# A change to a kernel

A Trainium2 kernel in Tile. Each change is traced through the code before it is run; then its result is given, and at the end why.

## The inputs

From the reference program:

~~~python
D_MODEL = 1024
BATCH = 1
SEQ = 512
DEPTH = 2
SSM_HEAD_DIM = 64
SSM_HEADS = D_MODEL // SSM_HEAD_DIM
SSM_WIDTH = SSM_HEADS * SSM_HEAD_DIM
SSM_GROUPS = 2
SSM_STATE = 128
SSM_CONV = 7
SSM_CHUNK = 128
ATTN_HEAD_DIM = 64
ATTN_HEADS = D_MODEL // ATTN_HEAD_DIM
ATTN_KV_HEADS = ATTN_HEADS // 4
ATTN_WIDTH = ATTN_HEADS * ATTN_HEAD_DIM
KV_WIDTH = ATTN_KV_HEADS * ATTN_HEAD_DIM
WINDOW = 128
ATTN_BLOCK = 128
KEY_SPAN = ATTN_BLOCK + 2 * WINDOW
REL_BUCKETS = 32
REL_MAX_DIST = 128
MIX_WIDTH = SSM_WIDTH + ATTN_WIDTH
D_FF = 256 * ((8 * D_MODEL // 3 + 255) // 256)
FFN_CONV = 3
NORM_EPS = 1e-6
BC_WIDTH = SSM_GROUPS * SSM_STATE
CONV_CH = SSM_WIDTH + 2 * BC_WIDTH
Z_END = SSM_WIDTH
XBC_END = Z_END + CONV_CH
DT_END = XBC_END + 2 * SSM_HEADS
Q_END = DT_END + ATTN_WIDTH
K_END = Q_END + KV_WIDTH
IN_COLS = K_END + KV_WIDTH
kernel_name = "hymba_ssd_swa_convffn_encoder"
_drawn_inputs = setup_inputs
def setup_inputs(seed: int = 0) -> dict:
    key = jax.random.key(seed)
    ks = jax.random.split(key, 20)
    f32 = jnp.float32
    def nrm(k, shape, scale):
        return jax.random.normal(k, shape, f32) * scale
    dt0 = jnp.exp(jax.random.uniform(ks[6], (DEPTH, 2, SSM_HEADS), f32,
                                     math.log(1e-3), math.log(1e-1)))
    return {
        "x": nrm(ks[0], (BATCH, SEQ, D_MODEL), 1.0),
        "rel_bias": nrm(ks[1], (REL_BUCKETS, ATTN_HEADS), 0.5),
        "norm1_w": 1.0 + nrm(ks[2], (DEPTH, D_MODEL), 0.05),
        "w_in": nrm(ks[3], (DEPTH, D_MODEL, IN_COLS), D_MODEL ** -0.5),
        "conv_w": nrm(ks[4], (DEPTH, SSM_CONV, CONV_CH), SSM_CONV ** -0.5),
        "conv_b": nrm(ks[5], (DEPTH, CONV_CH), 0.01),
        "dt_bias": dt0 + jnp.log(-jnp.expm1(-dt0)),
        "a_log": jnp.log(jax.random.uniform(ks[7], (DEPTH, 2, SSM_HEADS), f32, 1.0, 16.0)),
        "d_skip": 1.0 + nrm(ks[8], (DEPTH, SSM_HEADS), 0.1),
        "ssm_norm_w": 1.0 + nrm(ks[9], (DEPTH, SSM_WIDTH), 0.05),
        "attn_sink": nrm(ks[10], (DEPTH, ATTN_HEADS), 0.5),
        "w_out": nrm(ks[11], (DEPTH, MIX_WIDTH, D_MODEL), MIX_WIDTH ** -0.5),
        "norm2_w": 1.0 + nrm(ks[12], (DEPTH, D_MODEL), 0.05),
        "w_up": nrm(ks[13], (DEPTH, D_MODEL, 2 * D_FF), D_MODEL ** -0.5),
        "ffn_conv_w": nrm(ks[14], (DEPTH, FFN_CONV, D_FF), FFN_CONV ** -0.5),
        "ffn_conv_b": nrm(ks[15], (DEPTH, D_FF), 0.01),
        "w_down": nrm(ks[16], (DEPTH, D_FF, D_MODEL), D_FF ** -0.5),
        "final_norm_w": 1.0 + nrm(ks[17], (D_MODEL,), 0.05),
    }
def setup_inputs(seed=0):
    import zlib
    import numpy as np
    out = dict(_drawn_inputs(seed))
    spreads = {}
    factors = {'conv_b': 3.829, 'attn_sink': 8.0, 'ffn_conv_b': 8.0}
    for name, (base, spread) in spreads.items():
        noise = np.random.default_rng([zlib.crc32(name.encode()), seed]).standard_normal(out[name].shape)
        drawn = base * np.exp(spread * noise) if base else spread * noise
        out[name] = __import__('jax').numpy.asarray(drawn.astype(out[name].dtype))
    for name, factor in factors.items():
        out[name] = (out[name] * factor).astype(out[name].dtype)
    return out
~~~

## The kernel

This version passes the check below. Parts that the changes do not touch are left out, as marked.

~~~python
from contextlib import ExitStack
import concourse.bass as bass
import concourse.tile as tile
from concourse import mybir
from concourse._compat import with_exitstack
F32 = mybir.dt.float32
F32R = mybir.dt.float32r
AF = mybir.ActivationFunctionType
ALU = mybir.AluOpType
PSUM = bass.MemoryType.PSUM
DRAM = bass.MemoryType.DRAM
P = 128
L = 512
NT = L // P
D = 1024
KT = D // P
DEPTH = 2
GROUPS = 2
GH = 8
HD = 64
SSM_W = 1024
X0 = 1024
# ... lines 23 to 28 left out
NKV = 4
FF = 2816
FT = FF // P
SPAN = 384
NEG = -1.0e30
EPS = 1e-6
LAG = 2
TAIL = 3
WBUF = 3
RBUF = 3
RATE_A = 1.2
RATE_S = 1.4
# ... lines 41 to 64 left out
):
    nc = tc.nc
    mm, turn128 = nc.tensor.matmul, nc.tensor.transpose
    V, S, G = nc.vector, nc.scalar, nc.gpsimd
    def f(ap):
        return ap.bitcast(F32)
    def pool(name, **kw):
        return tc.tile_pool(name=name, **kw)
    cp = ctx.enter_context(pool("const", bufs=1))
    rawp = ctx.enter_context(pool("raw", bufs=RBUF))
    wp = ctx.enter_context(pool("wsplit", bufs=WBUF))
    tp = ctx.enter_context(pool("acts", bufs=9))
    xp = ctx.enter_context(pool("stream", bufs=4))
    smp = ctx.enter_context(pool("small", bufs=4))
# ... lines 79 to 82 left out
    def nm(s):
        uid[0] += 1
        return f"{s}_{uid[0]}"
    def dense_bank():
        return psd.tile([P, 512], F32, tag="d", name=nm("pd"))
    def small_bank():
        return pss.tile([P, 512], F32, tag="s", name=nm("psm"))
# ... lines 90 to 94 left out
    pos = {"raw": 0, "split": 0}
    def take(key):
        idx = order[key]
        with tc.high_priority():
            prep_split(idx + WBUF)
            prep_raw(idx + WBUF + RBUF - 1)
        return splits.pop(key)
    def kcols(w, kt0, nkt, c0, ncol):
        return w[kt0 * P : (kt0 + nkt) * P, c0 : c0 + ncol].rearrange("(k p) c -> p k c", p=P)
    def multi_unit(w, kt0, nkt, cols):
        tot = sum(c[1] for c in cols)
        pieces = []
        off = 0
        for c0, ncol in cols:
            pieces.append((kt0, nkt, c0, ncol, off, tot))
            off += ncol
        return pieces
    def prep_raw(n):
        while pos["raw"] < min(n, len(units)):
            key, (w, pieces) = units[pos["raw"]]
            raw = rawp.tile([P, 1024], F32, tag="raw", name=nm("raw"))
            for kt0, nkt, c0, ncol, off, pitch in pieces:
                dst = raw[:, : nkt * pitch].rearrange("p (k c) -> p k c", k=nkt)
                nc.sync.dma_start(dst[:, :, off : off + ncol], kcols(w, kt0, nkt, c0, ncol))
            raws[key] = raw
            pos["raw"] += 1
    def prep_split(n):
        while pos["split"] < min(n, len(units)):
            prep_raw(pos["split"] + 1)
            key, (w, pieces) = units[pos["split"]]
            used = pieces[0][1] * pieces[0][5]
            raw = raws.pop(key)
            hi = wp.tile([P, 1024], F32R, tag="whi", name=nm("whi"))
            lo = wp.tile([P, 1024], F32R, tag="wlo", name=nm("wlo"))
            if key in scaled:
                n = used // len(scaled[key])
                for k, col in enumerate(scaled[key]):
                    ks, wcol = slice(k * n, (k + 1) * n), nprm[:, col, key[0] : key[0] + 1]
                    S.activation(hi[:, ks], raw[:, ks], AF.Copy, scale=wcol)
                    V.scalar_tensor_tensor(lo[:, ks], raw[:, ks], wcol, f(hi[:, ks]), ALU.mult, ALU.subtract)
            else:
                S.copy(hi[:, :used], raw[:, :used])
                V.tensor_tensor(lo[:, :used], raw[:, :used], f(hi[:, :used]), ALU.subtract)
            splits[key] = (hi, lo)
            pos["split"] += 1
    def add_unit(key, w, kt0, nkt, cols):
        order[key] = len(units)
        units.append((key, (w, multi_unit(w, kt0, nkt, cols))))
    for i in range(DEPTH):
        wi, wo, wu, wd = w_in[i], w_out[i], w_up[i], w_down[i]
        for j, (k0, n) in enumerate(((0, 3), (3, 3), (6, 2))):
            add_unit((i, "vdt", j), wi, k0, n, [(V0, 256), (DT0, 32)])
        def pair(name, cols):
            for j in range(2):
                add_unit((i, name, j), wi, 4 * j, 4, cols)
        pair("k", [(K0, 256)])
        for nme in ("bc0", "q0", "xa0", "q1", "xb0", "q2", "bc1", "q3", "xa1", "xb1"):
            g = int(nme[-1])
            if nme[0] == "q":
                pair(nme, [(Q0 + 256 * g, 256)])
            elif nme[0] == "b":
                pair(nme, [(B0 + P * g, P), (C0 + P * g, P)])
            else:
                pair(nme, [(X0 + 512 * g + 256 * (nme[1] == "b"), 256)])
        for g in range(GROUPS):
            for half in range(2):
                pair(f"z{g}{half}", [(512 * g + 256 * half, 256)])
        for half in range(2):
            for j in range(6):
                kt0 = (8 + 2 * j) if j < 4 else 2 * (j - 4)
                add_unit((i, f"o{half}", j), wo, kt0, 2, [(512 * half, 512)])
                if j >= 4:
                    scaled[i, f"o{half}", j] = (kt0, kt0 + 1)
        for j in range(4):
            add_unit((i, "o2", j), wo, 4 + j, 1, [(0, 1024)])
            scaled[i, "o2", j] = (4 + j,)
        for p in range(FT // 2):
            for nme, c0 in (("g", 0), ("u", FF)):
                for j in range(2):
                    add_unit((i, f"{nme}{p}", j), wu, 4 * j, 4, [(c0 + 256 * p, 256)])
        for j in range(FT):
            add_unit((i, "dn", j), wd, j, 1, [(0, 1024)])
    def tri(name, op, base, cm, step, src):
        t = cp.tile([P, P], F32R, name=name)
        G.affine_select(out=t, in_=src, pattern=[[step, P]], compare_op=op, fill=0.0, base=base, channel_multiplier=cm)
        return t
    x_dram = dp.tile([L, D], F32, name="x_dram")
    def stream_tile():
        return xp.tile([P, D], F32, tag="x4", name=nm("x4"))
    def load_x(src):
        tiles = [stream_tile() for _ in range(NT)]
        for t in range(NT):
            nc.sync.dma_start(tiles[t], src[t * P : (t + 1) * P, :])
        return tiles
    def norm_weight(npool, src):
        wb = npool.tile([P, D], F32, tag="wb", name=nm("wb"), bufs=2)
        nc.sync.dma_start(wb, src.unsqueeze(0).broadcast_to([P, D]))
        return wb
    start = ExitStack()
    start.enter_context(tc.manual_schedule())
    first = ctx.enter_context(ExitStack())
    npool0 = first.enter_context(pool("norm1_0", bufs=1, reuse_waits="tile", side="right"))
    x_sb = [stream_tile() for _ in range(NT)]
    wrow = npool0.tile([1, D], F32, name="wrow")
    nc.scalar.dma_start(wrow, norm1_w[0:1])
    nc.sync.dma_start(x_sb[0], x_in[0:P])
    prep_raw(1)
    nc.sync.dma_start(x_sb[1], x_in[P : 2 * P])
    prep_raw(2)
    nc.sync.dma_start(x_sb[2], x_in[2 * P : 3 * P])
    prep_raw(3)
    nc.sync.dma_start(x_sb[3], x_in[3 * P : 4 * P])
    ones = cp.tile([P, P], F32, name="ones")
    G.memset(ones, 1.0)
    warm = cp.tile([P, 1], F32, name="warm")
    S.activation(warm, ones[:, 0:1], AF.Exp)
    ident = cp.tile([P, P], F32, name="ident")
    G.affine_select(out=ident, in_=ones, pattern=[[-1, P]], compare_op=ALU.is_equal, fill=0.0, base=0, channel_multiplier=1)
    mhalf = cp.tile([P, 1], F32, name="mhalf")
    G.memset(mhalf, -0.5)
    wb0 = npool0.tile([P, D], F32, name="wb0")
    for b in range(2):
# ... lines 217 to 219 left out
    def load_toep(g):
        src = table[4 * g : 4 * g + 4].unsqueeze(0).broadcast_to([P, 4, 512])
        nc.gpsimd.dma_start(toep[g].rearrange("h p c -> p h c"), src)
    def setup():
        for dst, row, n, r in ((cprm, crow, 12, DEPTH * 8), (fprm, frow, FT, DEPTH * 4), (nprm, nrow, KT, DEPTH)):
            ps = small_bank()
            pv = ps[:, : n * r].rearrange("p (a b) -> p a b", a=n)
            for j in range(n):
                turn128(pv[:, j, :], row[:, j * P : (j + 1) * P], ident[:r, :r])
            V.tensor_copy(dst, pv)
    def mm3(o, lh, ll, rh, rl, start, stop):
        mm(o, lh, rh, start=start, stop=False)
        mm(o, lh, rl, start=False, stop=False)
        mm(o, ll, rh, start=False, stop=stop)
    def act_tile(dt=F32R):
        return tp.tile([P, 4, L], dt, tag="t8", name=nm("t8"))
    def rstd_of(ss, n, width=1):
        ms = smp.tile([P, width], F32, tag=f"ms{width}", name=nm("ms"))
        G.tensor_scalar(ms, ss, 1.0 / n, EPS, ALU.mult, ALU.add)
        rs = smp.tile([P, width], F32, tag=f"rs{width}", name=nm("rs"))
        G.tensor_tensor(rs, ms, mhalf.broadcast_to([P, width]), ALU.pow)
        return rs
    def first_norm(t):
        xn = npool0.tile([P, D], F32, tag="xn", name=nm("xn"), bufs=2)
        ss = smp.tile([P, 1], F32, tag="ss1", name=nm("ss"))
        S.activation(xn, x_sb[t], AF.Square, scale=1.0 / 32.0, accum_out=ss)
        rs = smp.tile([P, 1], F32, tag="rs1", name=nm("rs"))
        G.tensor_scalar(rs, ss, EPS, None, ALU.add)
        G.tensor_tensor(rs, rs, mhalf, ALU.pow)
        yield
        for b in range(2):
            cs = slice(512 * b, 512 * b + 512)
            V.scalar_tensor_tensor(xn[:, cs], x_sb[t][:, cs], rs, wb0[:, cs], ALU.mult, ALU.mult)
        yield
        for b in range(2):
            turn_split(xn, t, b, hT)
        yield
    def turn_split(xn, t, b, dst):
        ps = small_bank()
        pv = ps.rearrange("p (k c) -> p k c", k=4)
        for j in range(4):
            kt = 4 * b + j
            turn128(pv[:, j, :], xn[:, kt * P : (kt + 1) * P], ident)
        h, l = dst[b]
        hs, ls = h[:, :, t * P : (t + 1) * P], l[:, :, t * P : (t + 1) * P]
        S.copy(hs, pv)
        V.tensor_tensor(ls, pv, f(hs), ALU.subtract)
    def norm_token(npool, t, wb, dst):
        xn = npool.tile([P, D], F32, tag="xn", name=nm("xn"), bufs=4)
        ss = smp.tile([P, 2], F32, tag="ss", name=nm("ss"))
        halves = [slice(512 * b, 512 * b + 512) for b in range(2)]
        for b, cs in enumerate(halves):
            sq = xn[:, cs]
            if dst is None and b == 0:
                G.tensor_tensor(sq, x_sb[t][:, cs], wb[:, cs], ALU.mult)
                sq = npool.tile([P, 512], F32, tag="sq", name=nm("sq"), bufs=2)
            S.activation(sq, x_sb[t][:, cs], AF.Square, scale=1.0 / 32.0, accum_out=ss[:, b : b + 1])
        rs = smp.tile([P, 1], F32, tag="rs1", name=nm("rs"))
        G.tensor_scalar(rs, ss[:, 0:1], ss[:, 1:2], EPS, ALU.add, ALU.add)
        G.tensor_tensor(rs, rs, mhalf, ALU.pow)
        for b, cs in enumerate(halves):
            if dst is None:
                if b == 0:
                    S.mul(xn[:, cs], xn[:, cs], rs)
                else:
                    V.scalar_tensor_tensor(xn[:, cs], x_sb[t][:, cs], rs, wb[:, cs], ALU.mult, ALU.mult)
                nc.sync.dma_start(out[t * P : (t + 1) * P, cs], xn[:, cs])
            elif b == 0:
                V.scalar_tensor_tensor(xn[:, cs], x_sb[t][:, cs], rs, wb[:, cs], ALU.mult, ALU.mult)
            else:
                S.mul(xn[:, cs], x_sb[t][:, cs], rs)
                G.tensor_tensor(xn[:, cs], xn[:, cs], wb[:, cs], ALU.mult)
        if dst is None:
            return
        for b in range(2):
            turn_split(xn, t, b, dst)
    def ws_part(key, j, acts, banks, w=None, sl=slice(0, L)):
        hi, lo = w or take(key + (j,))
        hv = hi.rearrange("p (k c) -> p k c", k=4)
        lv = lo.rearrange("p (k c) -> p k c", k=4)
        ah, al = acts[j]
        for c in range(2):
            cs = slice(c * P, (c + 1) * P)
            for k in range(4):
                mm3(
                    banks[c][:, sl],
                    hv[:, k, cs],
                    lv[:, k, cs],
                    ah[:, k, sl],
                    al[:, k, sl],
                    start=(j == 0 and k == 0),
                    stop=(j == 1 and k == 3),
                )
    def ws_pair(key, acts, parts=1):
        banks = [dense_bank() for _ in range(2)]
        if parts == 1:
            for j in range(2):
                ws_part(key, j, acts, banks)
        else:
            ws = [take(key + (j,)) for j in range(2)]
            n = L // parts
            for p in range(parts):
                for j in range(2):
                    ws_part(key, j, acts, banks, ws[j], slice(p * n, (p + 1) * n))
        return banks
    def bc_last(ap, n):
        return ap.unsqueeze(2).broadcast_to([P, ap.shape[1], n])
    def conv(dst, src, taps, bias, nt):
        half = nt // 2
        S.activation(dst, src, AF.Identity, bias=bias, scale=taps[half])
        for k in range(nt):
            d = k - half
            if d == 0:
                continue
            lo, hi = max(0, -d), min(L, L - d)
            V.scalar_tensor_tensor(dst[:, lo:hi], src[:, lo + d : hi + d], taps[k], dst[:, lo:hi], ALU.mult, ALU.add)
    class Side:
        def __init__(self):
            self.steps = []
            self.credit = 0.0
        def run(self, gen, rate):
            for _ in gen:
                self.credit = min(self.credit + rate, 2.0)
                while self.credit >= 1.0 and self.steps:
                    self.credit -= 1.0
                    self.steps.pop(0)()
        def finish(self):
            while self.steps:
                self.steps.pop(0)()
    hT = [(act_tile(), act_tile()) for _ in range(2)]
    t_le = tri("t_le", ALU.is_ge, 0, -1, 1, ones)
    t_ge = tri("t_ge", ALU.is_ge, 0, 1, -1, ones)
# ... lines 352 to 354 left out
    def bcast(name, src, width):
        t = cp.tile([P, width], F32, name=name)
        nc.scalar.dma_start(t, src.unsqueeze(0).broadcast_to([P, width]))
        return t
    dtb_all = bcast("dtb_all", dt_bias.rearrange("a b c -> (a b c)"), DEPTH * 32)
    alog_all = bcast("alog_all", a_log.rearrange("a b c -> (a b c)"), DEPTH * 32)
    skip_all = bcast("skip_all", d_skip.rearrange("a b -> (a b)"), DEPTH * 16)
    sink_all = bcast("sink_all", attn_sink.rearrange("a b -> (a b)"), DEPTH * 16)
    expa_all = cp.tile([P, DEPTH * 32], F32, name="expa_all")
    cprm = cp.tile([P, 12, DEPTH * 8], F32, name="cprm")
    fprm = cp.tile([P, FT, DEPTH * 4], F32, name="fprm")
    nprm = cp.tile([P, KT, DEPTH], F32, name="nprm")
    table = dp.tile([16, 512], F32, name="table")
    sums = [dp.tile([NT, 32, P], F32, name=f"sums{i}") for i in range(DEPTH)]
    toep = [dp.tile([4, P, 512], F32, name=f"toep{g}") for g in range(NKV)]
    setupx = ctx.enter_context(ExitStack())
    fp0 = setupx.enter_context(pool("setup", bufs=1, reuse_waits="tile", side="right"))
    rb = fp0.tile([32, 32], F32, name="rb")
    oh = fp0.tile([32, 512], F32, name="oh")
    tb = fp0.tile([32, 512], F32, name="tb")
# ... lines 375 to 378 left out
    crow = fp0.tile([DEPTH * 8, 1536], F32, name="crow")
    frow = fp0.tile([DEPTH * 4, FF], F32, name="frow")
    nrow = fp0.tile([DEPTH, SSM_W], F32, name="nrow")
# ... lines 382 to 387 left out
    def bias_table():
        ps_tb = small_bank()
        mm(ps_tb[:32, :], rb, oh, start=True, stop=True)
        V.tensor_copy(tb[:, 127:384], ps_tb[:32, 127:384])
        nc.gpsimd.dma_start(table, tb[:16, :])
        load_toep(0)
    for i in range(DEPTH):
        side = Side()
        with ExitStack() as mix:
            ep = mix.enter_context(pool(f"mixer_{i}", bufs=1, reuse_waits="tile"))
            def g_ws(key, acts, done):
                banks = [dense_bank() for _ in range(2)]
                for j in range(2):
                    ws_part(key, j, acts, banks)
                    if j == 1:
                        done(banks)
                    yield
            v_sb = ep.tile([P, NT, 256], F32, name=nm("v"))
            own = ep.tile([P, NT, 2, 16], F32, name=nm("own"))
            dts = ep.tile([P, NT, 32], F32, name=nm("dts"))
            ex = ep.tile([P, 6, NT, 16], F32, name=nm("ex"))
            sd = ep.tile([P, 2, NT, 16], F32, name=nm("sd"))
            run = ep.tile([P, NT, 2, 16], F32, name=nm("run"))
            xdt = ep.tile([P, NT, 32], F32, name=nm("xdt"))
            vb = [dense_bank() for _ in range(NT)]
            def vdt(t, j):
                k0, n = ((0, 3), (3, 3), (6, 2))[j]
                hv, lv = (w[:, : n * 288].rearrange("p (k c) -> p k c", k=n) for w in vw[j])
                sl = slice(t * P, (t + 1) * P)
                for k in range(n):
                    kt = k0 + k
                    ah, al = hT[kt // 4]
                    mm3(vb[t][:, :288], ah[:, kt % 4, sl], al[:, kt % 4, sl], hv[:, k], lv[:, k], kt == 0, kt == KT - 1)
                if j == 2:
                    S.copy(v_sb[:, t, :], vb[t][:, :256])
                    V.tensor_tensor(xdt[:, t, :], vb[t][:, 256:288], dtb_all[:, 32 * i : 32 * i + 32], ALU.add)
# ... lines 424 to 454 left out
            else:
                vw = [take((i, "vdt", j)) for j in range(3)]
                for t, j in ((t, j) for t in range(NT) for j in range(3)):
                    vdt(t, j)
            sp_e, sp_w, sp_w2, sp_a = (ep.tile([P, NT, 32], F32, name=nm("sp")) for _ in range(4))
# ... lines 460 to 480 left out
            def dt_sums():
                ps = small_bank()
                cum = ps[:, : 6 * 64].rearrange("p (n c h) -> p n c h", n=6, c=NT)
                for n, (m, o) in enumerate(
                    ((f(t_le), 0), (f(t_gt), 0), (f(t_ge), 16), (f(t_lt), 16), (ones, 0), (ones, 16))
                ):
                    mm(cum[:, n], m, sp_e[:, :, o : o + 16], start=True, stop=True)
                S.activation(ex, cum, AF.Exp)
                for d in range(2):
                    S.copy(run[:, :, d], cum[:, 2 * d])
                V.tensor_tensor(sd[:, 0], ex[:, 1], dts[:, :, 0:16], ALU.mult)
                V.tensor_tensor(sd[:, 1], ex[:, 3], dts[:, :, 16:32], ALU.mult)
            def dt_rows():
                psr = small_bank()
                for c in range(NT):
                    turn128(psr[:32, c * P : (c + 1) * P], run[:, c].rearrange("p d h -> p (d h)"), ident)
                runT = ep.tile([32, NT, P], F32, name=nm("runT"))
                V.tensor_copy(runT, psr[:32].rearrange("p (c l) -> p c l", c=NT))
                nc.gpsimd.dma_start(sums[i].rearrange("c r l -> r c l"), runT)
            def dt_own():
                V.tensor_scalar(sp_w, dts, 1e-37, None, ALU.max)
                S.activation(sp_a, sp_w, AF.Ln)
                S.activation(sp_w2, sp_a, AF.Exp, scale=-1.0)
                V.tensor_tensor(sp_w, sp_w, sp_w2, ALU.mult)
                V.scalar_tensor_tensor(sp_a, sp_w, -1.0, sp_a, ALU.add, ALU.add)
                V.tensor_tensor(
                    own.rearrange("p c d h -> p c (d h)"), sp_a, run.rearrange("p c d h -> p c (d h)"), ALU.subtract
                )
                V.tensor_tensor(own[:, :, 1], own[:, :, 1], own[:, :, 0], ALU.subtract)
# ... lines 510 to 518 left out
            def k_done(kb):
                for h in range(NKV):
                    r = (h % 2) * HD
                    src = kb[h // 2][r : r + HD, :]
                    for o in (0, HD):
                        S.copy(kst_h[o : o + HD, h], src)
                    for o in (0, HD):
                        V.tensor_tensor(kst_l[o : o + HD, h], src, f(kst_h[r : r + HD, h]), ALU.subtract)
            side.run(g_ws((i, "k"), hT, k_done), 0)
            class Item:
                pass
            def attn_scores(it):
# ... lines 531 to 536 left out
                m4 = smp.tile([P, 4], F32, tag="m4", name=nm("m4"))
                s4 = ap.tile([P, 4, SPAN + 2], F32, tag="s4", name=nm("s4"), bufs=3)
# ... lines 539 to 554 left out
                nm4 = smp.tile([P, 4], F32, tag="nm4", name=nm("nm4"))
                V.tensor_scalar(nm4, m4, -1.0, None, ALU.mult)
                den = smp.tile([P, 4], F32, tag="den", name=nm("den"))
# ... lines 558 to 561 left out
                rd = smp.tile([P, 4], F32, tag="rd", name=nm("rd"))
# ... lines 563 to 569 left out
            def attn_turn(it):
                it.pts = []
                for b in range(it.w // P):
                    ps = small_bank()
                    for h in range(4):
                        c = ((h % 2) * 2 + h // 2) * P
                        turn128(ps[:, c : c + P], it.s4[:, h, b * P : (b + 1) * P], ident)
                    pt = ap.tile([P, 512], F32, tag="pt", name=nm("pt"), bufs=4)
                    S.copy(pt, ps)
                    it.pts.append(pt)
# ... lines 580 to 593 left out
            def attn_push(it):
                line.append(it)
                k = len(line)
                if k >= LAG + 2 and line[k - LAG - 2]:
                    attn_values(line[k - LAG - 2])
                if k >= LAG + 1 and line[k - LAG - 1]:
                    attn_turn(line[k - LAG - 1])
                if it:
                    attn_scores(it)
            def g_q(g):
                def done(qb):
                    qst = []
                    for h in range(4):
                        q = ap.tile([P, L], F32R, tag="qst", name=nm("q"), bufs=8)
                        r = (h % 2) * HD
                        src = qb[h // 2][r : r + HD, :]
                        S.mul(q[r : r + HD], src, HD ** -0.5)
                        V.scalar_tensor_tensor(
                            q[HD - r : 2 * HD - r], src, HD ** -0.5, f(q[r : r + HD]), ALU.mult, ALU.subtract
                        )
                        qst.append(q)
                    mixA.append(stream_tile().rearrange("p (k c) -> p k c", k=2))
                    items = []
                    for n in range(NT):
                        it = Item()
                        it.g, it.n, it.qst, it.mix = g, n, qst, mixA[g]
                        items.append(it)
                    def first(items=items):
                        bias = []
                        for b in range(2):
                            bt = ap.tile([P, 2, SPAN], F32, tag="bias", name=nm("bias"), bufs=2)
                            src = bass.AP(
                                tensor=toep[g].tensor,
                                offset=toep[g].offset + 2 * b * P * 512 + 127,
                                ap=[[511, P], [P * 512, 2], [1, SPAN]],
                            )
                            nc.gpsimd.dma_start(bt, src)
                            bias.append(bt)
                        if i == 0 and g < NKV - 1:
                            load_toep(g + 1)
                        for it in items:
                            it.bias = bias
                    first()
                    for it in items:
                        side.steps.append(lambda it=it: attn_push(it))
                yield from g_ws((i, f"q{g}"), hT, done)
            turns = []
            def flush():
                while turns:
                    turns.pop(0)()
            def xbc(g, r):
                def stage(banks, cts, dsts):
                    for bank, ct, dst in zip(banks, cts, dsts):
                        prm = cprm[:, ct, 8 * i : 8 * i + 8]
                        conv(dst, bank, [prm[:, k : k + 1] for k in range(7)], prm[:, 7:8], 7)
                    for dst in dsts:
                        S.activation(dst, dst, AF.Silu)
                def bc_done(banks):
                    bT = ep.tile([P, L], F32, tag="xT", name=nm("bT"), bufs=2)
                    cT = ep.tile([P, L], F32, tag="cT", name=nm("cT"), bufs=2)
                    stage(banks, (8 + g, 10 + g), (bT, cT))
                    r.update(bT=bT, cT=cT)
                    turns.append(bc_turn)
                def bc_turn():
                    bT, cT = r["bT"], r["cT"]
                    ps = small_bank()
                    for c in range(NT):
                        turn128(ps[:, c * P : (c + 1) * P], bT[:, c * P : (c + 1) * P], ident)
                    bk = ep.tile([P, L], F32, tag="bk", name=nm("bk"), bufs=2)
                    S.copy(bk, ps)
                    cb = ep.tile([P, L], F32, tag="cb", name=nm("cb"), bufs=2)
                    ps = small_bank()
                    for c in range(NT):
                        sl = slice(c * P, (c + 1) * P)
                        mm(ps[:, sl], bT[:, sl], cT[:, sl], start=True, stop=True)
                    S.copy(cb, ps)
                    own_cb = smp.tile([P, NT], F32, tag="own_cb", name=nm("own_cb"))
                    for c in range(NT):
                        sl = slice(c * P, (c + 1) * P)
                        junk = ep.tile([P, P], F32, tag="junk", name=nm("junk"), bufs=1)
                        V.scalar_tensor_tensor(
                            junk, ps[:, sl], 1.0, ident, ALU.mult, ALU.mult, accum_out=own_cb[:, c : c + 1]
                        )
                    skf = ep.tile([P, NT, GH], F32, tag="skf", name=nm("skf"), bufs=2)
                    V.tensor_tensor(skf, dts[:, :, 16 + GH * g : 16 + GH * g + GH], bc_last(own_cb, GH), ALU.mult)
                    V.tensor_tensor(
                        skf,
                        skf,
                        skip_all[:, 16 * i + GH * g : 16 * i + GH * g + GH].unsqueeze(1).broadcast_to([P, NT, GH]),
                        ALU.add,
                    )
                    r.update(bk=bk, cb=cb, skf=skf)
                def x_done(b, banks):
                    flush()
                    if b == 0:
                        r["xk"] = act_tile(F32)
                    xk = r["xk"]
                    xTs = [ep.tile([P, L], F32, tag="xT", name=nm("xT"), bufs=2) for _ in range(2)]
                    stage(banks, (4 * g + 2 * b, 4 * g + 2 * b + 1), xTs)
                    for c2, xT in enumerate(xTs):
                        def turn(xT=xT, col=(2 * b + c2) * P):
                            ps = small_bank()
                            for c in range(NT):
                                turn128(ps[:, c * P : (c + 1) * P], xT[:, c * P : (c + 1) * P], ident)
                            S.copy(xk[:, :, col : col + P], ps.rearrange("p (c k) -> p c k", c=NT))
                        turns.append(turn)
                def bc_first(banks):
                    flush()
                    bc_done(banks)
                return [g_ws((i, f"bc{g}"), hT, bc_first)] + [
                    g_ws((i, f"{nme}{g}"), hT, lambda banks, b=b: x_done(b, banks)) for b, nme in enumerate(("xa", "xb"))
                ]
            def g_z(g, r):
                sz = act_tile(F32)
                r["sz"] = sz
                for half in range(2):
                    ws = [take((i, f"z{g}{half}", j)) for j in range(2)]
                    cs = slice(256 * half, 256 * half + 256)
                    for tp in range(2):
                        bank = dense_bank()
                        for t in (2 * tp, 2 * tp + 1):
                            o = bank[:, (t % 2) * 256 : (t % 2) * 256 + 256]
                            sl = slice(t * P, (t + 1) * P)
                            for kt in range(KT):
                                hv, lv = (w.rearrange("p (k c) -> p k c", k=4)[:, kt % 4] for w in ws[kt // 4])
                                ah, al = hT[kt // 4]
                                mm3(o, ah[:, kt % 4, sl], al[:, kt % 4, sl], hv, lv, kt == 0, kt == KT - 1)
                        flush()
                        S.activation(sz[:, 2 * tp : 2 * tp + 2, cs], bank.rearrange("p (t c) -> p t c", t=2), AF.Silu)
                        yield
            mixS = [None, None]
            def ssd_steps(sp, g, r):
                h0 = GH * g
                xk, bk, cT, cb, skf = (r[k] for k in ("xk", "bk", "cT", "cb", "skf"))
                def s2(tag, bufs):
                    return sp.tile([P, 512], F32, tag=tag, name=nm(tag), bufs=bufs)
                def v3(t):
                    return t.rearrange("p (h c) -> p h c", h=GH)
                def v4(t):
                    return t.rearrange("p (h c) -> p h c", h=4)
                prev = [{}, {}]
                def states(step):
                    for d in range(2):
                        c = step if d == 0 else NT - 1 - step
                        nxt = c + 1 if d == 0 else c - 1
                        xf = s2("xf", 2)
                        V.tensor_tensor(v3(xf), v3(xk[:, c]), bc_last(sd[:, d, c, h0 : h0 + GH], HD), ALU.mult)
                        st = s2("st", 6)
                        if step:
                            G.tensor_tensor(v3(st), v3(prev[d][c]), bc_last(ex[:, 4 + d, c, h0 : h0 + GH], HD), ALU.mult)
                        ps = small_bank()
                        mm(ps, bk[:, c * P : (c + 1) * P], xf, start=True, stop=True)
                        if step:
                            V.tensor_tensor(st, st, ps, ALU.add)
                        else:
                            S.copy(st, ps)
                        prev[d][nxt] = st
                rows, ems, pys = {}, {}, {}
                def fetch(u):
                    c, hq = u // 2, 2 * g + u % 2
                    rw = sp.tile([P, 2, 4, P], F32, tag="rows", name=nm("rows"), bufs=3)
                    src = bass.AP(
                        tensor=sums[i].tensor,
                        offset=sums[i].offset + (c * 32 + 4 * hq) * P,
                        ap=[[0, P], [16 * P, 2], [1, 4 * P]],
                    )
                    nc.gpsimd.dma_start(rw.rearrange("p d h l -> p d (h l)"), src)
                    rows[u] = rw
                def decay(u):
                    c, hh = u // 2, h0 + 4 * (u % 2)
                    rw = rows.pop(u)
                    for h in range(4):
                        S.activation(rw[:, 1, h], rw[:, 1, h], AF.Identity, bias=own[:, c, 1, hh + h : hh + h + 1])
                    V.copy_predicated(rw[:, 0], behind.unsqueeze(1).broadcast_to([P, 4, P]), rw[:, 1])
                    for h in range(4):
                        S.activation(rw[:, 0, h], rw[:, 0, h], AF.Exp, bias=own[:, c, 0, hh + h : hh + h + 1])
                    em = s2("em", 3)
                    V.tensor_tensor(
                        v4(em), rw[:, 0], cb[:, c * P : (c + 1) * P].unsqueeze(1).broadcast_to([P, 4, P]), ALU.mult
                    )
                    ems[u] = em
                def inner(u):
                    c, half = u // 2, u % 2
                    if half == 0:
                        pys[c] = small_bank()
                    for h in range(4):
                        hc = (4 * half + h) * HD
                        mm(
                            pys[c][:, hc : hc + HD],
                            ems[u][:, h * P : (h + 1) * P],
                            xk[:, c, hc : hc + HD],
                            start=True,
                            stop=True,
                        )
                def outer(c):
                    y = s2("y", 2)
                    G.tensor_tensor(v3(y), v3(xk[:, c]), bc_last(skf[:, c], HD), ALU.mult)
                    for d in range(2):
                        if c not in prev[d]:
                            continue
                        po = small_bank()
                        mm(po, cT[:, c * P : (c + 1) * P], prev[d][c], start=True, stop=True)
                        yo = s2("yo", 2)
                        V.tensor_tensor(v3(yo), v3(po), bc_last(ex[:, 2 * d, c, h0 : h0 + GH], HD), ALU.mult)
                        G.tensor_tensor(y, y, yo, ALU.add)
                    V.tensor_tensor(y, y, pys[c], ALU.add)
                    sz = r["sz"]
                    V.tensor_tensor(sz[:, c], sz[:, c], y, ALU.mult)
                    ss = smp.tile([P, 1], F32, tag="gss", name=nm("gss"))
                    S.activation(y, sz[:, c], AF.Square, accum_out=ss)
                    rss[c] = rstd_of(ss, 512)
                rss = {}
                def turn(c):
                    sz = r["sz"]
                    if mixS[g] is None:
                        mixS[g] = (act_tile(), act_tile())
                    V.tensor_scalar(sz[:, c], sz[:, c], rss[c], None, ALU.mult)
                    ps = small_bank()
                    pv = ps.rearrange("p (k c) -> p k c", k=4)
                    for j in range(4):
                        turn128(pv[:, j], sz[:, c, j * P : (j + 1) * P], ident)
                    h, l = (m[:, :, c * P : (c + 1) * P] for m in mixS[g])
                    S.copy(h, pv)
                    V.tensor_tensor(l, pv, f(h), ALU.subtract)
                def step(k):
                    if k + 1 in range(8):
                        fetch(k + 1)
                    if k - 1 in range(NT - 1):
                        states(k - 1)
                    if k - 2 in range(8):
                        inner(k - 2)
                    if k - 1 in range(8):
                        decay(k - 1)
                    c, odd = divmod(k - 2, 2)
                    if odd and c in range(NT):
                        outer(c)
                return [lambda k=k: step(k) for k in range(-1, 10)] + [lambda c=c: turn(c) for c in range(NT)]
            r0, r1 = {}, {}
            xs0, xs1 = xbc(0, r0), xbc(1, r1)
            dense = [xs0[0], g_q(0), xs0[1], g_q(1), xs0[2], g_q(2), xs1[0], g_q(3), xs1[1], xs1[2]]
            later = {1: dt_sums, 3: dt_rows, 5: dt_own}
            for n, gen in enumerate(dense):
                side.run(gen, RATE_A if n > 1 else 0)
                if n in later:
                    later[n]()
                if n == 7:
                    side.steps += [lambda: attn_push(None)] * (LAG + 1)
            flush()
            side.finish()
            apx.close()
            spx = ExitStack()
            sp = spx.enter_context(pool(f"ssd_{i}", bufs=1, reuse_waits="tile"))
            side.steps += ssd_steps(sp, 0, r0)
            side.run(g_z(0, r0), RATE_S)
            side.run(g_z(1, r1), RATE_S)
            mixT = []
            for b in range(2):
                h, l = act_tile(), act_tile()
                for k in range(4):
                    a = mixA[2 * b + k // 2][:, k % 2]
                    S.copy(h[:, k], a)
                    V.tensor_tensor(l[:, k], a, f(h[:, k]), ALU.subtract)
                mixT.append((h, l))
            side.steps += ssd_steps(sp, 1, r1)
            x_sb = load_x(x_in if i == 0 else x_dram)
            def g_out(half):
                banks = [dense_bank() for _ in range(NT)]
                for j in range(6):
                    hi, lo = take((i, f"o{half}", j))
                    hv = hi.rearrange("p (k c) -> p k c", k=2)
                    lv = lo.rearrange("p (k c) -> p k c", k=2)
                    for t in range(NT):
                        for k in range(2):
                            kt = 2 * j + k
                            ah, al = mixT[kt // 4] if kt < 8 else mixS[0]
                            sl = slice(t * P, (t + 1) * P)
                            mm3(banks[t], ah[:, kt % 4, sl], al[:, kt % 4, sl], hv[:, k], lv[:, k], kt == 0, kt == 11)
                    if j == 5:
                        for t in range(NT):
                            xs = x_sb[t][:, half * 512 : half * 512 + 512]
                            V.tensor_tensor(xs, xs, banks[t], ALU.add)
                    yield
            for half in range(2):
                side.run(g_out(half), RATE_S)
            side.finish()
            spx.close()
        def token_outer(key, nkt, acts, after):
            banks = [(dense_bank(), small_bank()) for _ in range(NT)]
            def part(t, kts, ws):
                sl = slice(t * P, (t + 1) * P)
                for half in range(2):
                    for kt, (hi, lo) in zip(kts, ws):
                        ah, al = acts(kt)
                        cs = slice(512 * half, 512 * half + 512)
                        mm3(banks[t][half], ah[:, sl], al[:, sl], hi[:, cs], lo[:, cs], kt == 0, kt == nkt - 1)
            for kt in range(nkt - TAIL):
                w = take(key + (kt,))
                for t in range(NT):
                    part(t, (kt,), (w,))
            kts = range(nkt - TAIL, nkt)
            last = [take(key + (kt,)) for kt in kts]
            for t in range(NT):
                part(t, kts, last)
                for half in range(2):
                    xs = x_sb[t][:, half * 512 : half * 512 + 512]
                    V.tensor_tensor(xs, xs, banks[t][half], ALU.add)
                if t:
                    after(t - 1)
            after(NT - 1)
        with ExitStack() as ffn:
            fp = ffn.enter_context(pool(f"ffn_{i}", bufs=1, reuse_waits="tile"))
            h2 = [(act_tile(), act_tile()) for _ in range(2)]
            wb = norm_weight(fp, norm2_w[i])
            token_outer(
                (i, "o2"),
                4,
                lambda kt: (mixS[1][0][:, kt], mixS[1][1][:, kt]),
                lambda t: norm_token(fp, t, wb, h2),
            )
            p_sb = []
            for ft in range(0, FT, 4):
# ... lines 915 to 917 left out
                else:
                    p_sb += [fp.tile([P, L], F32, name=nm("p")) for _ in range(FT - ft)]
            for p in range(FT // 2):
                gb = ws_pair((i, f"g{p}"), h2, 2 if p == 0 else 1)
                sg = []
                for c in range(2):
                    ft = 2 * p + c
                    prm = fprm[:, ft, 4 * i : 4 * i + 4]
                    s = fp.tile([P, L], F32, tag="sg", name=nm("sg"), bufs=4)
                    conv(s, gb[c], [prm[:, k : k + 1] for k in range(3)], prm[:, 3:4], 3)
                    S.activation(s, s, AF.Silu)
                    sg.append(s)
                ub = ws_pair((i, f"u{p}"), h2)
# ... lines 931 to 933 left out
            def p_split(kt):
                if kt not in cache:
                    h = fp.tile([P, L], F32R, tag="ph", name=nm("ph"), bufs=3)
                    l = fp.tile([P, L], F32R, tag="pl", name=nm("pl"), bufs=3)
                    S.copy(h, p_sb[kt])
                    V.tensor_tensor(l, p_sb[kt], f(h), ALU.subtract)
                    cache[kt] = (h, l)
                return cache[kt]
            lastw = i == DEPTH - 1
            wb = norm_weight(fp, final_norm_w if lastw else norm1_w[i + 1])
            hT = None if lastw else [(act_tile(), act_tile()) for _ in range(2)]
            def after(t):
                norm_token(fp, t, wb, hT)
                if not lastw:
                    nc.sync.dma_start(x_dram[t * P : (t + 1) * P, :], x_sb[t])
            token_outer((i, "dn"), FT, p_split, after)
_INS = [
# ... lines 951 to 953 left out
def _onehot():
    import numpy as np
    starts = (12, 16, 23, 32, 46, 64, 91)
    oh = np.zeros((32, 512), np.float32)
    for m in range(127, 384):
        rel = m - 255
        n = abs(rel)
        b = n if n < 8 else 8 + sum(n >= s for s in starts)
        oh[b + (16 if rel > 0 else 0), m] = 1.0
    return oh
def kernel(**inputs):
    import numpy as _np
# ... lines 966 to 974 left out
    for name, a in given.items():
        arrays[f"in_{name}_dram"] = a
        args.append(nc.dram_tensor(f"in_{name}_dram", a.shape, _mybir.dt.from_np(a.dtype), kind="ExternalInput").ap())
    args.append(nc.dram_tensor("out_0_dram", (L, D), F32, kind="ExternalOutput").ap())
    with _tile.TileContext(nc) as tc:
        encoder_kernel(tc, *args)
    r = _run(nc, [arrays], core_ids=[0])
    return r.results[0]["out_0_dram"].reshape(1, L, D)
~~~

## The check

Each version is built for the chip and then run in the instruction-level simulator with its race detector on. The run must end, and the outputs must be finite and agree with the reference within bounds. A version can fail by a data race, a semaphore race, a deadlock, NaN or inf, wrong values, a read of memory that it has not written, or a refusal by the build. The simulator fills memory that was never written with NaN and refuses most reads of bytes that still belong to an earlier tile. Tile gives a tile its slot at its first write; tiles of one tag take their slots in the order in which the code first writes them, while other ready work may be reordered; a deadlock over slots is found when the kernel is built.

## Change 1, to the kernel above

~~~diff
--- before.py
+++ after.py
@@ -157,8 +157,8 @@
             else:
                 pair(nme, [(X0 + 512 * g + 256 * (nme[1] == "b"), 256)])
         for g in range(GROUPS):
-            for half in range(2):
-                pair(f"z{g}{half}", [(512 * g + 256 * half, 256)])
+            for j in range(4):
+                add_unit((i, f"z{g}", j), wi, 2 * j, 2, [(512 * g, 512)])
         for half in range(2):
             for j in range(6):
                 kt0 = (8 + 2 * j) if j < 4 else 2 * (j - 4)
@@ -706,21 +706,21 @@
             def g_z(g, r):
                 sz = act_tile(F32)
                 r["sz"] = sz
-                for half in range(2):
-                    ws = [take((i, f"z{g}{half}", j)) for j in range(2)]
-                    cs = slice(256 * half, 256 * half + 256)
-                    for tp in range(2):
-                        bank = dense_bank()
-                        for t in (2 * tp, 2 * tp + 1):
-                            o = bank[:, (t % 2) * 256 : (t % 2) * 256 + 256]
-                            sl = slice(t * P, (t + 1) * P)
-                            for kt in range(KT):
-                                hv, lv = (w.rearrange("p (k c) -> p k c", k=4)[:, kt % 4] for w in ws[kt // 4])
-                                ah, al = hT[kt // 4]
-                                mm3(o, ah[:, kt % 4, sl], al[:, kt % 4, sl], hv, lv, kt == 0, kt == KT - 1)
-                        flush()
-                        S.activation(sz[:, 2 * tp : 2 * tp + 2, cs], bank.rearrange("p (t c) -> p t c", t=2), AF.Silu)
-                        yield
+                banks = [dense_bank() for _ in range(NT)]
+                for j in range(4):
+                    hi, lo = take((i, f"z{g}", j))
+                    hv = hi.rearrange("p (k c) -> p k c", k=2)
+                    lv = lo.rearrange("p (k c) -> p k c", k=2)
+                    for t in range(NT):
+                        sl = slice(t * P, (t + 1) * P)
+                        for k in range(2):
+                            kt = 2 * j + k
+                            ah, al = hT[kt // 4]
+                            mm3(banks[t], ah[:, kt % 4, sl], al[:, kt % 4, sl], hv[:, k], lv[:, k], kt == 0, kt == KT - 1)
+                        if j == 3:
+                            S.activation(sz[:, t], banks[t], AF.Silu)
+                    flush()
+                    yield
             mixS = [None, None]
             def ssd_steps(sp, g, r):
                 h0 = GH * g
@@ -827,7 +827,7 @@
                     c, odd = divmod(k - 2, 2)
                     if odd and c in range(NT):
                         outer(c)
-                return [lambda k=k: step(k) for k in range(-1, 10)] + [lambda c=c: turn(c) for c in range(NT)]
+                return [lambda k=k: step(k) for k in range(-1, 10)], [lambda c=c: turn(c) for c in range(NT)]
             r0, r1 = {}, {}
             xs0, xs1 = xbc(0, r0), xbc(1, r1)
             dense = [xs0[0], g_q(0), xs0[1], g_q(1), xs0[2], g_q(2), xs1[0], g_q(3), xs1[1], xs1[2]]
@@ -843,7 +843,8 @@
             apx.close()
             spx = ExitStack()
             sp = spx.enter_context(pool(f"ssd_{i}", bufs=1, reuse_waits="tile"))
-            side.steps += ssd_steps(sp, 0, r0)
+            steps0, turns0 = ssd_steps(sp, 0, r0)
+            side.steps += steps0
             side.run(g_z(0, r0), RATE_S)
             side.run(g_z(1, r1), RATE_S)
             mixT = []
@@ -854,7 +855,10 @@
                     S.copy(h[:, k], a)
                     V.tensor_tensor(l[:, k], a, f(h[:, k]), ALU.subtract)
                 mixT.append((h, l))
-            side.steps += ssd_steps(sp, 1, r1)
+            steps1, turns1 = ssd_steps(sp, 1, r1)
+            for n in range(NT):
+                side.steps += [steps1[n], turns0[n]]
+            side.steps += steps1[NT:] + turns1
             x_sb = load_x(x_in if i == 0 else x_dram)
             def g_out(half):
                 banks = [dense_bank() for _ in range(NT)]
~~~

### Trace

**1. The diff, hunk by hunk.**
- Units: `z{g}{half}` pairs (4 k-tiles × 256 columns) become `z{g}` units j=0..3 (2 k-tiles × 512 columns); tags `raw`, `whi`, `wlo`.
- `g_z`: four dense banks are opened at once, the loop runs over j with a yield per j, and Silu writes `sz[:, t]` at j=3.
- `ssd_steps` now returns two lists: 11 steps (k=-1..9) and 4 turns.
- Group 0: only `steps0` is queued before `g_z(0)`.
- Group 1: the queue gets `steps1[n], turns0[n]` for n=0..3, then `steps1[4:]` and `turns1`.

**2. Are the new units consistent?** `add_unit((i, "z0", j), wi, 2*j, 2, [(512*g, 512)])` gives one piece of pitch 512, so 2 × 512 = 1024 floats fill `raw` exactly. Keys are added z0 j=0..3, then z1 j=0..3, and `take((i, f"z{g}", j))` reads them in that order. Each `take` keeps units idx..idx+2 split, which is three slots, and all readers of unit idx-1 are already written in the code. For j=3, k=1, kt is 7, so the operands are `hT[1]` index 3 and `hv[:, 1]`. That is the right weight block.

**3. PSUM in `g_z`.** Each bank holds 512 fp32 columns, one full 2 KiB bank. The start flag is set only at kt=0 and stop only at kt=7. Nothing else starts a group in that bank, so the zero-region rule on the Trainium skill's PSUM page is met: its clear covers the whole bank, and one group owns it. Four dense banks are also held by `vb` and by `g_out`, so the number fits.

**4. Could `outer(0)` read `sz` before Silu writes it?** All of `sz` is now written only at j=3, before the fourth yield. `outer(0)` is step k=3, list index 4, so at most four steps may run at the first three yields. The credit rule is `min(self.credit + rate, 2.0)` with rate 1.4. Take the incoming credit c:
- c ≥ 0.6: 2, 1, 1 steps, 0.8 left.
- 0.2 ≤ c < 0.6: 1, 2, 1 steps, 0.4 left.
- c < 0.2: 1, 1, 2 steps, 0 left.

Each case gives four, indices 0..3. The fourth yield comes after `S.activation(sz[:, t], banks[t], AF.Silu)`, so this closes.

**5. `flush()` moved.** The line `flush()` before `side.finish()` already empties `turns`, and `g_z` adds none. `r["bk"]` and the others exist before `ssd_steps` reads them.

**6. How many steps of group 0 have run when `g_out` begins?** The eight yields of the two `g_z` runs continue the three cases:
- First: yield 4 gives 2 (total 6, credit 0); yields 5..8 give 1, 1, 2, 1. Total 11, credit 0.4.
- Second: yield 4 gives 1 (total 5, credit 0.8); then 2, 1, 1, 2. Total 11, credit 0.
- Third: yield 4 gives 1 (total 5, credit 0.4); then 1, 2, 1, 1. Total 10, credit 0.8.

So at most `steps0[10]`, which holds `outer(3)`, remains, and it stands ahead of the new entries. `rss[c]` is therefore set before each `turns0`.

**7. The small tags under interleaving.** Tag `rs1` has four slots, filled by group 0's `rss`. The next writer is group 1's `outer(0)`, index 4 of `steps1`, queued after `turns0[3]`. No slot is wanted before its last reader is written. The `t8` count is xk1, sz0, sz1, four `mixT` and two `mixS[0]`, nine of nine, with xk0 done after `outer(3)`.

**8. Small banks.** `pys[0]` is opened at `steps1[3]`; then come `turns0[3]`, two banks in `states(2)` and one `po` before `pys[0]` is read. Slots are taken from a free pool, and the turn's bank is free after its copy and subtract, so three slots serve the short-lived ones. No cycle shows.

**9. Is `mixS[0]` complete when `g_out` reads it?** The reader is `ah, al = mixT[kt // 4] if kt < 8 else mixS[0]`, so kt=8 at j=4 is the first use. It loops over t=0..3 with `sl = slice(t * P, (t + 1) * P)`. The writer of chunk c is `turn(c)`: `S.copy(h, pv)` and the subtract into `l`. All four turns must therefore stand in the code before j=4, that is, within the yields of j=0..3.

Steps run at those four yields, from step 6:
- credit 0.4: 1, 2, 1, 1 = 5.
- credit 0: 1, 1, 2, 1 = 5.
- credit 0.8: 2, 1, 1, 2 = 6, the first being `steps0[10]`.

In each case five entries of the new queue run: `steps1[0], turns0[0], steps1[1], turns0[1], steps1[2]`. Only chunks 0 and 1 are written. `turns0[2]` is the sixth entry and `turns0[3]` the eighth.

In the earlier order the four turns stood directly behind `steps0`, needing 4 of 5 entries, or 5 of 6 in the third case. The interleaving doubles that to 8.

**10. Does anything else emit the missing turns?** Between the queue's extension and j=4 there are only `load_x`, the dense banks, `take` and the matmuls. `side.finish()` comes after both halves. `mixS[0]` is no longer None after `turns0[0]`, so Python raises nothing.

The matmuls for j=4, t=2 thus read `ah[:, 0, 256:384]` of a tile whose columns 256..511 have no earlier writer under that name. Tile derives dependencies from the order of the code, so the later write in `turns0[2]` becomes a write after this read and does not feed it. The slot previously held another `t8` tile, an `hT` or `xk` tile, so its bytes still belong to that one.

**11. Weighing.** The units, the banks, `sz` and the tags hold. The `mixS[0]` read in `g_out(0)` at j=4, chunks 2 and 3, is made before its writes for each possible credit and in layer 0 already. It does not depend on timing. The forecast is a refused read of bytes that `mixS[0]` never wrote; wrong values or NaN would only follow from it.

Verdict before the run: it reads memory that it has not written, or goes out of bounds (chance of passing: 4 in 100).

### Result

The version read memory that it had not written, or went out of bounds.

~~~text
RuntimeError: Attempt to read data for sbuf tensor t8_589_3012 (id: 416) accessed memory that's potentially conflicting with
  - t8_13_124 (line 235, id: 22)
~~~

## Trying a fix

Step 9 found it. The message's t8_589_3012 (id 416) is the read tile, which fits `mixS[0]`; t8_13_124 (line 235, id 22) is the earlier `t8` tile, likely of `hT`. Pairing each `turns0[n]` with `steps1[n]` in one entry puts all four turns before j=4.

~~~diff
--- before.py
+++ after.py
@@ -858,5 +858,5 @@
             steps1, turns1 = ssd_steps(sp, 1, r1)
             for n in range(NT):
-                side.steps += [steps1[n], turns0[n]]
+                side.steps.append(lambda n=n, a=steps1, b=turns0: (a[n](), b[n]()))
             side.steps += steps1[NT:] + turns1
             x_sb = load_x(x_in if i == 0 else x_dram)
~~~

At least five new entries run before j=4 for every incoming credit, and the four turns now need four. The order of steps and turns is unchanged, so `rs1` stays within four slots and `outer(0)` still follows `turns0[3]`. The queue shrinks to 15 entries, so `turns1` may all fall inside `g_out(1)`: `sz1`, four `mixT`, two `mixS[0]` and two `mixS[1]` fill nine `t8` slots exactly. That and the small banks are the remaining risk, which looks low. Chance of passing: 88 in 100.

The patched version passed the check.

The run confirms the patch for the simulator; the patched version was not run on a chip. It cures the fault: all four `turns0` calls stand in the code before j=4, with one entry to spare. The order stays `steps1[n], turns0[n]`, but the two share one entry, so in the code no matmul group of `g_out` can come between them. The pass does not settle which tile `t8_13_124` was; "likely of `hT`" stays an inference.

## Why change 1 failed

The order of the read and the writes comes from the code: only group 0's `turn(c)` writes chunk c of `mixS[0]`, and a write placed behind the read cannot feed it. The refusal comes from the check: the simulator refuses most reads of bytes that still belong to an earlier tile, this matmul's among them.

Before change 1 the lines were protected because the turns stood directly behind group 0's steps. By the code a chip would be harmed too (not run): the matmuls would multiply another tile's bytes.

The trace in hindsight. The forecast was right, and step 9 decided it. The recount agrees; with the printed rates layer 0 enters `g_z` with credit about 0.8, the first of the three cases.

Step 11 is false in "bytes that `mixS[0]` never wrote": `turns0[2]` and `turns0[3]` write them later, as step 10 says itself.

Step 2 is false in "Each `take` keeps units idx..idx+2 split" beyond the first scaled unit. There `prep_split` rebinds its own `n` to 512, more than the number of units, so from layer 0's `take` of `o0`, j=2, the loop writes the splits of all remaining units, layer 1's `z` units among them. The sentence holds for layer 0's `z` units, and the kernel before change 1 does the same, so this is not the cause.

Step 8's three remaining small slots rest on a left-out pool line, though `token_outer`, with four dense and four small banks, supports them.

The result settles that the read is refused. Since the patched version keeps the new units, the four-bank `g_z`, the split lists and the order of steps and turns, their doubts close for the simulator.

To carry over. When writer steps drained by a credit counter are requeued among other steps, count for each reader the entries run before it in the code, and check that every writer of what it reads is among them or already run.
